# A change to a kernel

A Trainium2 kernel in Tile. Each change is traced through the code before it is run; then its result is given, and at the end why.

## The inputs

From the reference program:

~~~python
D_MODEL = 1024
BATCH = 1
SEQ = 512
DEPTH = 2
N_HEADS = 16
N_KV_HEADS = 4
HEAD_DIM = 64
GROUP = N_HEADS // N_KV_HEADS
ATTN_WIDTH = N_HEADS * HEAD_DIM
KV_WIDTH = N_KV_HEADS * HEAD_DIM
WINDOW = 128
BLOCK = 128
ATTN_IN = 2 * ATTN_WIDTH + 2 * KV_WIDTH
POOL_WIDTH = D_MODEL
POOL_WINDOWS = (2, 4, 8, 16)
N_POOL_GROUPS = len(POOL_WINDOWS)
POOL_GC = POOL_WIDTH // N_POOL_GROUPS
POOL_IN = 2 * POOL_WIDTH
N_MIXERS = 2
N_A = (DEPTH + 1) // 2
N_B = DEPTH // 2
EPS = 1e-6
CHUNK = 64
Q_BLOCK = 128
ROPE_THETA = 10000.0
SB_HEAD_DIM = 64
SB_WIDTH = D_MODEL // 2
SB_HEADS = SB_WIDTH // SB_HEAD_DIM
DF_HEAD_DIM = 64
DF_WIDTH = D_MODEL - SB_WIDTH
DF_HEADS = DF_WIDTH // (2 * DF_HEAD_DIM)
MIX_WIDTH = SB_WIDTH + DF_WIDTH
PROJ_WIDTH = 3 * SB_WIDTH + 3 * DF_WIDTH
D_FF = 4 * D_MODEL
_drawn_inputs = setup_inputs
def setup_inputs(seed=0):
    out = dict(first_inputs(seed))
    for name, value in second_inputs(seed + 1).items():
        if name != "x":
            out[name + "_2"] = value
    return out
def setup_inputs(seed=0):
    import zlib
    import numpy as np
    out = dict(_drawn_inputs(seed))
    spreads = {}
    factors = {'attn_sinks': 8.0,
     'attn_norm_2': 4.056,
     'subln_norm_2': 7.766,
     'lam_q2_2': 8.0,
     'mlp_norm_2': 3.682,
     'final_norm_2': 2.845}
    for name, (base, spread) in spreads.items():
        noise = np.random.default_rng([zlib.crc32(name.encode()), seed]).standard_normal(out[name].shape)
        drawn = base * np.exp(spread * noise) if base else spread * noise
        out[name] = __import__('jax').numpy.asarray(drawn.astype(out[name].dtype))
    for name, factor in factors.items():
        out[name] = (out[name] * factor).astype(out[name].dtype)
    return out
~~~

## The kernel

This version passes the check below.

~~~python
import math
from contextlib import ExitStack, contextmanager
import concourse.bass as bass
import concourse.tile as tile
from concourse import mybir
from concourse._compat import with_exitstack
F32 = mybir.dt.float32
F32R = mybir.dt.float32r
AF = mybir.ActivationFunctionType
ALU = mybir.AluOpType
PSUM = bass.MemoryType.PSUM
KEPT = ("wst", "whi", "wlo", "t", "ev", "ssa", "sh", "sl", "rstd")
P = 128
NT = 5
S = 512
KT = 8
EPS = 1e-6
DEPTH = 2
POOL_WINDOWS = (2, 4, 8, 16)
LAM_INIT = [0.8 - 0.6 * math.exp(-0.3 * l) for l in range(DEPTH)]
C_NORM = 0
C_FINAL = 16
C_ATTN = 24
C_MLP = 40
C_FNORM = 56
C_SCALE = 64
C_SUBLN = 72
N_COLS = 74
@with_exitstack
def two_blocks_kernel(ctx: ExitStack, tc: tile.TileContext, a, out):
    nc = tc.nc
    ctr = [0]
    cp = ctx.enter_context(tc.tile_pool(name="cp", bufs=1))
    sp_ = ctx.enter_context(tc.tile_pool(name="sp", bufs=2))
    pp = ctx.enter_context(tc.tile_pool(name="pp", bufs=1, space=PSUM))
    where = {}
    @contextmanager
    def phase(name, *tags):
        with tc.tile_pool(name=name, bufs=1, reuse_waits="tile") as pool:
            old = dict(where)
            where.update({t: pool for t in tags or (None,)})
            yield
            where.clear()
            where.update(old)
    def sb(shape, dt, tag, bufs):
        ctr[0] += 1
        pool = sp_ if tag in KEPT or tag[:2] in ("xh", "xl") else where.get(tag) or where[None]
        return pool.tile(shape, dt, tag=tag, name=f"{tag}_{ctr[0]}", bufs=bufs)
    def const(shape, dt, tag):
        return cp.tile(shape, dt, tag=tag, name=tag)
    def bank(tag, bufs, shape=(P, 512)):
        ctr[0] += 1
        return pp.tile(list(shape), F32, tag=tag, name=f"{tag}_{ctr[0]}", bufs=bufs)
    def f32(ap):
        return ap.bitcast(F32)
    def mm(o, l, r, start, stop):
        nc.tensor.matmul(o, lhsT=l, rhs=r, start=start, stop=stop, skip_group_check=True)
    def weights(src, nk=KT):
        with tc.high_priority():
            st = sb([P, KT, P], F32, "wst", 2)
            nc.sync.dma_start(st[:, :nk, :], src)
            hi = sb([P, KT, P], F32R, "whi", 3)
            nc.scalar.activation(hi[:, :nk, :], st[:, :nk, :], AF.Copy)
            lo = sb([P, KT, P], F32R, "wlo", 3)
            nc.vector.tensor_sub(lo[:, :nk, :], st[:, :nk, :], f32(hi[:, :nk, :]))
        return hi, lo
    def lin(src, xh, xl):
        nk = len(xh)
        hi, lo = weights(src, nk)
        ps = bank("lin", 2)
        for k in range(nk):
            mm(ps, hi[:, k, :], xh[k], k == 0, False)
            mm(ps, hi[:, k, :], xl[k], False, False)
            mm(ps, lo[:, k, :], xh[k], False, k == nk - 1)
        return ps
    x = []
    def hold_x(name, src):
        ctr[0] += 1
        pool = tc.alloc_tile_pool(name=name, bufs=1, side="right", reuse_waits="tile")
        x.clear()
        for k in range(KT):
            t = pool.tile([P, S], F32, tag=f"x{k}", name=f"{name}_{k}")
            (nc.scalar if k % 2 else nc.gpsimd).dma_start(t, src[k])
            x.append(t)
        return pool
    dpool = ctx.enter_context(tc.tile_pool(name="dram", bufs=1, space=bass.MemoryType.DRAM))
    def rows(v):
        return [v[k * P:(k + 1) * P, :] for k in range(KT)]
    def spill(k, kept):
        t = dpool.tile([P, S], F32, tag=f"xd{len(kept)}_{ctr[0]}", name=f"xd{len(kept)}_{ctr[0]}")
        nc.gpsimd.dma_start(t, x[k])
        kept.append(t)
    xpool = hold_x("x_in", rows(a["x"]))
    par = const([P, N_COLS], F32, "par")
    nc.scalar.dma_start(par, a["par"])
    sinks = const([P, 16], F32, "sinks")
    nc.scalar.dma_start(sinks, a["sinks"])
    lamv = sb([P, DEPTH * 4, 64], F32, "t", NT)
    nc.gpsimd.dma_start(lamv, a["lamv"])
    sq = const([P, 4, P], F32, "sq")
    nc.gpsimd.dma_start(sq, a["sq"])
    ident = sq[:, 0, :]
    sqr = const([P, 3, P], F32R, "sqr")
    nc.vector.tensor_copy(sqr, sq[:, 1:4, :])
    ones, ntri, nones = sqr[:, 0, :], sqr[:, 1, :], sqr[:, 2, :]
    msb = const([P, P], F32, "msb")
    nc.gpsimd.dma_start(msb, a["msb"])
    inv = const([P, 4, 16], F32, "inv")
    nc.gpsimd.dma_start(inv, a["inv"])
    one = const([P, 1], F32, "one")
    nc.vector.memset(one, 1.0)
    zero = const([P, 1], F32, "zero")
    nc.vector.memset(zero, 0.0)
    nsinks = const([P, 16], F32, "nsinks")
    nc.vector.tensor_scalar(nsinks, sinks, -1.0, None, op0=ALU.mult)
    hscale = const([P, 8], F32, "hscale")
    nc.vector.tensor_scalar(hscale, par[:, C_SCALE:C_SCALE + 8], 0.5, None, op0=ALU.mult)
    gsub = const([P, DEPTH], F32, "gsub")
    for l in range(DEPTH):
        nc.vector.tensor_scalar(gsub[:, l:l + 1], par[:, C_SUBLN + l:C_SUBLN + l + 1],
                                1.0 - LAM_INIT[l], None, op0=ALU.mult)
    nlam = const([P, DEPTH], F32, "nlam")
    ldot = const([P, DEPTH * 2], F32, "ldot")
    for l in range(DEPTH):
        for m in range(2):
            j = sb([P, S], F32, "t", NT)[:, 0:64]
            nc.vector.tensor_tensor_reduce(
                out=j, in0=lamv[:, l * 4 + 2 * m, :], in1=lamv[:, l * 4 + 2 * m + 1, :],
                scale=1.0, scalar=0.0, op0=ALU.mult, op1=ALU.add,
                accum_out=ldot[:, l * 2 + m:l * 2 + m + 1])
    lexp = const([P, DEPTH * 2], F32, "lexp")
    nc.scalar.activation(lexp, ldot, AF.Exp)
    for l in range(DEPTH):
        nc.vector.scalar_tensor_tensor(nlam[:, l:l + 1], lexp[:, 2 * l + 1:2 * l + 2], -LAM_INIT[l],
                                       lexp[:, 2 * l:2 * l + 1], op0=ALU.add, op1=ALU.subtract)
    def split(src, tagh, tagl, bufs, shape, hi_eng=None, lo_eng=None):
        bh, bl = bufs if isinstance(bufs, tuple) else (bufs, bufs)
        h = sb(shape, F32R, tagh, bh)
        if hi_eng is None or hi_eng is nc.scalar:
            nc.scalar.activation(h, src, AF.Copy)
        else:
            hi_eng.tensor_copy(h, src)
        lo = sb(shape, F32R, tagl, bl)
        (lo_eng or nc.vector).tensor_sub(lo, src, f32(h))
        return h, lo
    class Norm:
        def __init__(self):
            self.h, self.l, self.acc = [], [], {}
        def square(self, key, k, src):
            if k == 0:
                self.acc[key] = sb([P, S], F32, "ssa", 1) if key == "a" else sb([P, S], F32, "t", NT)
                self.last = nc.scalar.activation(self.acc[key], src, AF.Square)
            else:
                t = sb([P, S], F32, "t", NT)
                self.last = nc.scalar.activation(t, src, AF.Square)
                e = nc.vector if k >= KT - 2 else nc.gpsimd
                e.tensor_add(self.acc[key], self.acc[key], t)
        def scaled(self, k, src, gcol):
            h = sb([P, S], F32R, f"xh{k}", 1)
            nc.scalar.activation(h, src, AF.Copy, scale=gcol)
            lo = sb([P, S], F32R, f"xl{k}", 1)
            nc.vector.scalar_tensor_tensor(lo, src, gcol, f32(h), op0=ALU.mult, op1=ALU.subtract)
            self.h.append(h)
            self.l.append(lo)
        def total(self, key):
            return colsum(self.acc[key])
    def colsum(src):
        h, lo = split(src, "sh", "sl", 1, [P, S])
        ps = bank("tr", 1)
        mm(ps, ones, h, True, False)
        mm(ps, ones, lo, False, True)
        return ps
    nosync = mybir.DependencyInfo(mybir.DependencyClass.NoSync, mybir.DependencyReason.DATA)
    acts = {}
    def order(later, earlier):
        tc.add_manual_dep(later.ins, earlier.ins.name, nosync, reason="table")
    def exp_ln_table(after):
        load = nc.scalar.preload_act_table_set("natural_log_exp_and_others")
        if after is not None:
            order(load, after)
        acts["load"] = load
    def rsqrt(v, tag, bufs=2):
        y = sb([P, S], F32, "t", NT)
        ln = nc.scalar.activation(y, v, AF.Ln)
        if "load" in acts:
            order(ln, acts.pop("load"))
        nc.scalar.activation(y, y, AF.Exp, scale=-0.5)
        b = sb([P, S], F32, "t", NT)
        nc.scalar.activation(b, y, AF.Square)
        nc.vector.scalar_tensor_tensor(b, b, -0.5, v, op0=ALU.mult, op1=ALU.mult)
        r = sb([P, S], F32, tag, bufs)
        nc.vector.scalar_tensor_tensor(r, b, 1.5, y, op0=ALU.add, op1=ALU.mult)
        return r
    def rstd(ps, n, tag="rstd", bufs=2):
        v = sb([P, S], F32, "t", NT)
        nc.vector.tensor_scalar(v, ps, 1.0 / n, EPS, op0=ALU.mult, op1=ALU.add)
        return rsqrt(v, tag, bufs)
    def evac(ps, r, tag="ev", bufs=4):
        t = sb([P, S], F32, tag, bufs)
        nc.vector.tensor_mul(t, ps, r)
        return t
    def stack(src, p0, tag, bufs):
        o0 = 64 - p0
        t = sb([P, S], F32R, tag, bufs)
        nc.scalar.activation(t[p0:p0 + 64, :], src[p0:p0 + 64, :], AF.Copy)
        nc.vector.tensor_sub(t[o0:o0 + 64, :], src[p0:p0 + 64, :], f32(t[p0:p0 + 64, :]))
        return t
    def doubled(src, p0, tagh, tagl, bufs):
        o0 = 64 - p0
        h = sb([P, S], F32R, tagh, bufs)
        lo = sb([P, S], F32R, tagl, bufs)
        s = src[p0:p0 + 64, :]
        nc.scalar.activation(h[p0:p0 + 64, :], s, AF.Copy)
        nc.scalar.activation(h[o0:o0 + 64, :], s, AF.Copy)
        nc.vector.tensor_sub(lo[p0:p0 + 64, :], s, f32(h[p0:p0 + 64, :]))
        nc.vector.tensor_sub(lo[o0:o0 + 64, :], s, f32(h[p0:p0 + 64, :]))
        return h, lo
    def to_tokens(src):
        ps = bank("tr", 1, (P, 4, P))
        for b in range(4):
            nc.tensor.transpose(ps[:, b, :], src[:, b * P:(b + 1) * P], ident)
        return ps
    def v_pair(src, tag, bufs):
        ps = to_tokens(src)
        res = []
        for h in range(2):
            t = sb([P, 4, P], F32R, tag, bufs)
            nc.scalar.activation(t[:, :, 0:64], ps[:, :, h * 64:h * 64 + 64], AF.Copy)
            nc.vector.tensor_sub(t[:, :, 64:128], ps[:, :, h * 64:h * 64 + 64], f32(t[:, :, 0:64]))
            res.append(t)
        return res
    def silu2(z):
        t = sb([P, S], F32, "at", 4)
        nc.scalar.activation(t, z, AF.Tanh, scale=0.5)
        nc.vector.scalar_tensor_tensor(t, t, 1.0, z, op0=ALU.add, op1=ALU.mult)
        return t
    def add_to_x(k, ps):
        nc.vector.tensor_add(x[k], x[k], ps)
    def norm_into(col, after=None):
        n = Norm()
        def prep(k):
            if col is not None:
                n.scaled(k, x[k], par[:, col + k:col + k + 1])
            n.square("a", k, x[k])
        return n, prep
    def out_half(w, half, th, tl, after=None):
        for j in range(KT):
            add_to_x(j, lin(w[j][:, half * 4:half * 4 + 4, :], th[half * 4:half * 4 + 4],
                            tl[half * 4:half * 4 + 4]))
            if after is not None:
                after(j)
    def swa_block(g, n, Q, kh, kl, v, O, mswa):
        nk = 1 if n == 0 else 2
        w = nk * P
        k0 = (n + 1) * P - w
        negm = sb([P, 4], F32, "negm", 3)
        den = sb([P, 4], F32, "den", 3)
        pt = sb([P, 4, 256], F32, "p", 2)
        for pr in range(2):
            ps = bank("sc", 3, (P, 2, 256))
            for e in range(2):
                q = Q[2 * pr + e][:, n * P:(n + 1) * P]
                mm(ps[:, e, :w], q, kh[:, k0:k0 + w], True, False)
                mm(ps[:, e, :w], q, kl[:, k0:k0 + w], False, True)
            for e in range(2):
                j = 2 * pr + e
                nc.vector.tensor_tensor_reduce(
                    out=pt[:, j, :w], in0=ps[:, e, :w], in1=mswa[:, 256 - w:], scale=-0.125,
                    scalar=nsinks[:, 4 * g + j:4 * g + j + 1], op0=ALU.add, op1=ALU.min,
                    accum_out=negm[:, j:j + 1])
        for j in range(4):
            nc.scalar.activation(pt[:, j, :w], pt[:, j, :w], AF.Exp, scale=-1.0,
                                 bias=negm[:, j:j + 1], accum_out=den[:, j:j + 1])
        es = sb([P, 4], F32, "es", 3)
        nc.vector.tensor_add(es, sinks[:, 4 * g:4 * g + 4], negm)
        nc.scalar.activation(es, es, AF.Exp)
        nc.vector.tensor_add(den, den, es)
        nc.vector.reciprocal(den, den)
        for j in range(4):
            e = nc.vector if j % 2 else nc.gpsimd
            e.tensor_scalar(pt[:, j, :w], pt[:, j, :w], den[:, j:j + 1], None, op0=ALU.mult)
        pv = bank("pv", 2)
        for b in range(nk):
            tr = bank("tr", 1)
            for j in range(4):
                nc.tensor.transpose(tr[:, j * P:(j + 1) * P], pt[:, j, b * P:(b + 1) * P], ident)
            h, lo = split(tr, "pth", "ptl", 2, [P, S])
            vb = v[:, n - nk + 1 + b, :]
            mm(pv, vb, h, b == 0, False)
            mm(pv, vb, lo, False, b == nk - 1)
        pv4 = pv.rearrange("p (t e q) -> p t e q", t=2, e=2)
        tmp = sb([P, 2, P], F32, "pvt", 2)
        nc.scalar.activation(tmp[0:64], pv4[64:128, :, 0, :], AF.Copy)
        nc.scalar.activation(tmp[64:128], pv4[0:64, :, 1, :], AF.Copy)
        c = slice(n * P, (n + 1) * P)
        nc.vector.tensor_add(O[0:64, :, c], pv4[0:64, :, 0, :], tmp[0:64])
        nc.vector.tensor_add(O[64:128, :, c], pv4[64:128, :, 1, :], tmp[64:128])
    def swa_layer(nrm, r, prep):
        win = a["attn_in"]
        oh, ol = [], []
        with phase("swa"):
            mswa = sb([P, 256], F32, "mswa", 1)
            nc.gpsimd.dma_start(mswa, a["mswa"])
            for i in range(2):
                kf = evac(lin(win[8 + i], nrm.h, nrm.l), r)
                K = [doubled(kf, p0, "pkh", "pkl", 4) for p0 in (0, 64)]
                V = v_pair(evac(lin(win[10 + i], nrm.h, nrm.l), r), "v", 4)
                for g in (2 * i, 2 * i + 1):
                    Q = []
                    for t in range(2):
                        qf = evac(lin(win[2 * g + t], nrm.h, nrm.l), r)
                        Q += [stack(qf, p0, "qs", 8) for p0 in (0, 64)]
                    O = sb([P, 2, S], F32, "o", 2)
                    for n in range(4):
                        swa_block(g, n, Q, *K[g % 2], V[g % 2], O, mswa)
                    for t in range(2):
                        A = silu2(evac(lin(win[12 + 2 * g + t], nrm.h, nrm.l), r))
                        og = sb([P, S], F32, "at", 4)
                        nc.vector.scalar_tensor_tensor(og, O[:, t, :], 0.5, A, op0=ALU.mult, op1=ALU.mult)
                        h, lo = split(og, "uh", "ul", 8, [P, S])
                        oh.append(h)
                        ol.append(lo)
        yield
        out_half(a["attn_out"], 0, oh, ol)
        out_half(a["attn_out"], 1, oh, ol, prep)
    def pool_layer(nrm, r, after):
        pin = a["pool_in"]
        oh, ol = [], []
        mixw = None
        for g in range(4):
            w = POOL_WINDOWS[g]
            th, tl = [], []
            for i in range(2):
                ps = lin(pin[2 * g + i], nrm.h, nrm.l)
                u = sb([P, 16 + S], F32, "u", 2)
                nc.gpsimd.memset(u[:, 0:16], 0.0)
                nc.vector.tensor_mul(u[:, 16:], ps, r)
                s, sh, c = u, 1, 0
                while sh < w:
                    t = sb([P, 16 + S], F32, "ws", 3)
                    c += sh
                    nc.gpsimd.tensor_add(t[:, c:], s[:, c:], s[:, c - sh:16 + S - sh])
                    s = t
                    sh *= 2
                pz = sb([P, S], F32, "at", 4)
                nc.vector.scalar_tensor_tensor(pz, s[:, 16:], 1.0 / w, u[:, 16:],
                                               op0=ALU.mult, op1=ALU.subtract)
                e = sb([P, 16], F32, "pe", 2)
                nc.vector.tensor_mul(e, s[:, 16:32], inv[:, g, :])
                nc.vector.tensor_sub(pz[:, 0:16], e, u[:, 16:32])
                h, lo = split(pz, "pth", "ptl", 4, [P, S])
                th.append(h)
                tl.append(lo)
            A = [silu2(evac(lin(pin[8 + 2 * g + i], nrm.h, nrm.l), r)) for i in range(2)]
            if g % 2 == 0:
                mixw = weights(a["mix"][g // 2])
            for d in range(2):
                ps = bank("lin", 2)
                for k in range(2):
                    c = (g % 2) * 4 + d * 2 + k
                    mm(ps, mixw[0][:, c, :], th[k], k == 0, False)
                    mm(ps, mixw[0][:, c, :], tl[k], False, False)
                    mm(ps, mixw[1][:, c, :], th[k], False, k == 1)
                og = sb([P, S], F32, "at", 4)
                f = 2 * g + d
                nc.vector.scalar_tensor_tensor(og, ps, hscale[:, f:f + 1], A[d], op0=ALU.mult, op1=ALU.mult)
                h, lo = split(og, "uh", "ul", 8, [P, S])
                oh.append(h)
                ol.append(lo)
        for k in range(KT):
            add_to_x(k, lin(a["pool_out"][k], oh, ol))
            after(k)
    def sb_head(KS, QH, QL, vt, p0, O):
        sph, spl, wh, wl = {}, {}, {}, {}
        for kt in range(3, -1, -1):
            c0 = kt * P
            n = S - c0
            yield
            z = bank("sc", 3)
            kb = KS[:, c0:c0 + P]
            mm(z[:, :n], kb, QH[:, c0:], True, False)
            mm(z[:, :n], kb, QL[:, c0:], False, False)
            nc.vector.tensor_add(z[:, :P], z[:, :P], msb)
            t = sb([P, S], F32, "at", 5)
            nc.scalar.activation(t[:, :n], z[:, :n], AF.Abs)
            nc.scalar.activation(t[:, :n], t[:, :n], AF.Exp, scale=-1.0)
            nc.scalar.activation(t[:, :n], t[:, :n], AF.Ln, bias=one)
            nc.vector.scalar_tensor_tensor(t[:, :n], z[:, :n], 0.0, t[:, :n], op0=ALU.max, op1=ALU.add)
            sph[kt], spl[kt] = split(t[:, :n], f"sph{kt}", f"spl{kt}", 2, [P, n], hi_eng=nc.vector)
            mm(z[:, :n], ntri, sph[kt], False, False)
            mm(z[:, :n], ntri, spl[kt], False, kt == 3)
            for k2 in range(kt + 1, 4):
                o = (k2 - kt) * P
                mm(z[:, o:n], nones, sph[k2], False, False)
                mm(z[:, o:n], nones, spl[k2], False, k2 == 3)
            wt = sb([P, S], F32, "at", 5)
            nc.scalar.activation(wt[:, :n], z[:, :n], AF.Exp)
            wh[kt], wl[kt] = split(wt[:, :n], f"wh{kt}", f"wl{kt}", 2, [P, n])
        pv = bank("pv", 2)
        for kt in range(4):
            mm(pv[:, kt * P:], vt[:, kt, :], wh[kt], kt == 0, False)
            mm(pv[:, kt * P:], vt[:, kt, :], wl[kt], False, kt == 3)
        tmp = sb([P, S], F32, "at", 5)
        o0 = 64 - p0
        nc.scalar.activation(tmp[p0:p0 + 64], pv[o0:o0 + 64], AF.Copy)
        nc.vector.tensor_add(O[p0:p0 + 64], pv[p0:p0 + 64], tmp[p0:p0 + 64])
    def roped(ps, cs):
        r = sb([P, S], F32, "at", 3)
        for q in range(4):
            s0 = (q ^ 1) * 32
            nc.scalar.activation(r[q * 32:q * 32 + 32], ps[s0:s0 + 32], AF.Copy)
        t = evac(ps, cs[:, 0, :])
        nc.gpsimd.tensor_mul(r, r, cs[:, 1, :])
        nc.vector.tensor_add(t, t, r)
        return t
    def df_head(KS, QH, QL, vh, vl, mdf, l):
        pth = sb([P, 4, S], F32R, "dph", 1)
        ptl = sb([P, 4, S], F32R, "dpl", 1)
        for qt in range(4):
            n = (qt + 1) * P
            negm = sb([P, 2], F32, "dnm", 3)
            den = sb([P, 2], F32, "dden", 3)
            e2 = sb([P, 2, S], F32, "p", 2)
            for m in range(2):
                ps = bank("sc", 3)
                mm(ps[:, :n], QH[m][:, qt * P:(qt + 1) * P], KS[m][:, :n], True, False)
                mm(ps[:, :n], QL[m][:, qt * P:(qt + 1) * P], KS[m][:, :n], False, True)
                nc.vector.tensor_tensor_reduce(
                    out=e2[:, m, :n], in0=ps[:, :n], in1=mdf[:, S - n:], scale=-0.125, scalar=3.0e38,
                    op0=ALU.add, op1=ALU.min, accum_out=negm[:, m:m + 1])
                nc.scalar.activation(e2[:, m, :n], e2[:, m, :n], AF.Exp, scale=-1.0,
                                     bias=negm[:, m:m + 1], accum_out=den[:, m:m + 1])
            nc.vector.reciprocal(den, den)
            nc.vector.tensor_mul(den[:, 1:2], den[:, 1:2], nlam[:, l:l + 1])
            nc.vector.tensor_scalar(e2[:, 1, :n], e2[:, 1, :n], den[:, 1:2], None, op0=ALU.mult)
            nc.vector.scalar_tensor_tensor(e2[:, 0, :n], e2[:, 0, :n], den[:, 0:1], e2[:, 1, :n],
                                           op0=ALU.mult, op1=ALU.add)
            tr = bank("tr", 1, (P, 4, P))
            for kt in range(qt + 1):
                nc.tensor.transpose(tr[:, kt, :], e2[:, 0, kt * P:(kt + 1) * P], ident)
            c = slice(qt * P, (qt + 1) * P)
            nc.scalar.activation(pth[:, 0:qt + 1, c], tr[:, 0:qt + 1, :], AF.Copy)
            nc.vector.tensor_sub(ptl[:, 0:qt + 1, c], tr[:, 0:qt + 1, :], f32(pth[:, 0:qt + 1, c]))
        pv = bank("pv", 2)
        for kt in range(4):
            c0 = kt * P
            mm(pv[:, c0:], vh[:, kt, :], pth[:, kt, c0:], kt == 0, False)
            mm(pv[:, c0:], vh[:, kt, :], ptl[:, kt, c0:], False, False)
            mm(pv[:, c0:], vl[:, kt, :], pth[:, kt, c0:], False, kt == 3)
        sq_ = sb([P, S], F32, "at", 3)
        nc.scalar.activation(sq_, pv, AF.Square)
        r = rstd(colsum(sq_), P, "at", 3)
        o = sb([P, S], F32, "at", 3)
        nc.vector.scalar_tensor_tensor(o, pv, gsub[:, l:l + 1], r, op0=ALU.mult, op1=ALU.mult)
        return split(o, "dh", "dl", 4, [P, S])
    def together(*gens):
        gens = list(gens)
        while gens:
            gens = [g for g in gens if next(g, gens) is not gens]
    def mixer_layer(l, nrm, r, prep):
        w2 = a["w_in2"][l]
        xh, xl = nrm.h, nrm.l
        oh, ol = [], []
        with phase(f"sb{l}"):
            r8 = sb([P, S], F32, "r8", 1)
            nc.vector.tensor_scalar(r8, r, 0.125, None, op0=ALU.mult)
            for i in range(4):
                vv = v_pair(evac(lin(w2[8 + i], xh, xl), r), "v", 4)
                kf = evac(lin(w2[4 + i], xh, xl), r)
                KS = [stack(kf, p0, "qs", 4) for p0 in (0, 64)]
                qf = evac(lin(w2[i], xh, xl), r8)
                QQ = [doubled(qf, p0, "pkh", "pkl", 4) for p0 in (0, 64)]
                O = sb([P, S], F32, "o", 2)
                together(*[sb_head(KS[h], QQ[h][0], QQ[h][1], vv[h], h * 64, O) for h in range(2)])
                h, lo = split(O, "uh", "ul", 4, [P, S])
                oh.append(h)
                ol.append(lo)
        yield
        with phase(f"df{l}"):
            mdf = sb([P, S], F32, "mdf", 1)
            nc.gpsimd.dma_start(mdf, a["mdf"])
            cs = sb([P, 2, S], F32, "cs", 1)
            nc.gpsimd.dma_start(cs, a["rope"])
            for j in range(2):
                nc.gpsimd.tensor_mul(cs[:, j, :], cs[:, j, :], r)
            for i in range(4):
                kf = roped(lin(w2[16 + i], xh, xl), cs)
                KS = [stack(kf, p0, "qs", 3) for p0 in (0, 64)]
                qf = roped(lin(w2[12 + i], xh, xl), cs)
                QQ = [doubled(qf, p0, "pkh", "pkl", 3) for p0 in (0, 64)]
                tr = to_tokens(evac(lin(w2[20 + i], xh, xl), r))
                vh, vl = split(tr, "v", "vl", (2, 2), [P, 4, P])
                h, lo = df_head(KS, [q[0] for q in QQ], [q[1] for q in QQ], vh, vl, mdf, l)
                oh.append(h)
                ol.append(lo)
            out_half(a["w_o2"][l], 0, oh, ol)
            out_half(a["w_o2"][l], 1, oh, ol, prep)
    def ff_layer(l, nrm, r, after):
        def ff1(c, j, U):
            ps = lin(a["w_ff1"][l][8 * c + j], nrm.h, nrm.l)
            t = sb([P, S], F32, "ev", 4)
            nc.vector.scalar_tensor_tensor(t, ps, 0.0, r, op0=ALU.max, op1=ALU.mult)
            h = sb([P, S], F32R, "uh", 11)
            nc.scalar.activation(h, t, AF.Square)
            t2 = sb([P, S], F32, "ev", 4)
            nc.gpsimd.tensor_mul(t2, t, t)
            lo = sb([P, S], F32R, "ul", 11)
            nc.vector.tensor_sub(lo, t2, f32(h))
            U.append((h, lo))
        U = []
        for j in range(KT):
            ff1(0, j, U)
        for c in range(4):
            Un = []
            if c < 3:
                ff1(c + 1, 0, Un)
            for j in range(KT):
                add_to_x(j, lin(a["w_ff2"][l][c][j], [u[0] for u in U], [u[1] for u in U]))
                if c == 3:
                    after(j)
            if c < 3:
                for j in range(1, KT):
                    ff1(c + 1, j, Un)
            U = Un
    exp_ln_table(None)
    nrm, prep = norm_into(C_NORM)
    for k in range(KT):
        prep(k)
    r = rstd(nrm.total("a"), 1024)
    xpool.release()
    with phase("swa_out", "uh", "ul"):
        nxt, prep = norm_into(C_NORM + 8)
        g = swa_layer(nrm, r, prep)
        next(g)
        xpool = hold_x("x_in2", rows(a["x"]))
        next(g, None)
    nrm = nxt
    exp_ln_table(nrm.last)
    r = rstd(nrm.total("a"), 1024)
    nxt = Norm()
    def boundary(k):
        nxt.square("a", k, x[k])
        nc.gpsimd.tensor_scalar(x[k], x[k], par[:, C_FINAL + k:C_FINAL + k + 1], None, op0=ALU.mult)
        nxt.scaled(k, x[k], par[:, C_ATTN + k:C_ATTN + k + 1])
        nxt.square("b", k, x[k])
    with phase("pool"):
        pool_layer(nrm, r, boundary)
    nrm = nxt
    exp_ln_table(nrm.last)
    rf = rstd(nrm.total("a"), 1024)
    v2 = sb([P, S], F32, "t", NT)
    nc.scalar.activation(v2, rf, AF.Square)
    nc.vector.scalar_tensor_tensor(v2, nrm.total("b"), 1.0 / 1024, v2, op0=ALU.mult, op1=ALU.mult)
    nc.vector.tensor_scalar(v2, v2, EPS, None, op0=ALU.add)
    r2 = rsqrt(v2, "t", NT)
    r = sb([P, S], F32, "rstd", 2)
    nc.vector.tensor_mul(r, r2, rf)
    xd = []
    for k in range(KT):
        nc.gpsimd.tensor_mul(x[k], x[k], rf)
        spill(k, xd)
    for l in range(DEPTH):
        xpool.release()
        with phase(f"mix{l}", "uh", "ul"):
            nxt, prep = norm_into(C_MLP + 8 * l)
            g = mixer_layer(l, nrm, r, prep)
            next(g)
            xpool = hold_x(f"xm{l}", xd)
            next(g, None)
        nrm = nxt
        r = rstd(nrm.total("a"), 1024)
        xd = []
        with phase(f"ff{l}"):
            nxt, prep = norm_into(C_ATTN + 8 if l == 0 else None)
            def after(k):
                prep(k)
                if l == 0:
                    spill(k, xd)
            ff_layer(l, nrm, r, after)
        nrm = nxt
        r = rstd(nrm.total("a"), 1024)
    for k in range(KT):
        o = sb([P, S], F32, "ev", 4)
        nc.vector.scalar_tensor_tensor(o, x[k], par[:, C_FNORM + k:C_FNORM + k + 1], r,
                                       op0=ALU.mult, op1=ALU.mult)
        (nc.sync, nc.scalar, nc.gpsimd)[k % 3].dma_start(out[k * P:(k + 1) * P, :], o)
    xpool.release()
def _constants():
    import numpy as np
    i = np.arange(P)
    sq = np.zeros((P, 4, P), np.float32)
    sq[:, 0, :] = np.eye(P)
    sq[:, 1, :] = 1.0
    sq[:, 2, :] = np.where(i[:, None] >= i[None, :], -1.0, 0.0)
    sq[:, 3, :] = -1.0
    kj = np.arange(256)
    diff = i[:, None] + P - kj[None, :]
    mswa = np.where((diff >= 0) & (diff < P), 0.0, -1.0e30).astype(np.float32)
    mdf = np.zeros((P, S), np.float32)
    mdf[0:64, S - 64:] = -1.0e30
    msb = np.where(i[:, None] < i[None, :], 0.0, -1.0e30).astype(np.float32)
    fr = np.float32(1.0) / np.float32(10000.0) ** (np.arange(0, 64, 2, dtype=np.float32) / np.float32(64))
    ang = np.arange(S, dtype=np.float32)[None, :] * fr.astype(np.float32)[:, None]
    cos = np.cos(ang.astype(np.float64)).astype(np.float32)
    sin = np.sin(ang.astype(np.float64)).astype(np.float32)
    rope = np.stack([np.concatenate([cos] * 4), np.concatenate([-sin, sin, -sin, sin])], axis=1)
    inv = np.zeros((P, 4, 16), np.float32)
    for g, w in enumerate(POOL_WINDOWS):
        inv[:, g, :] = (1.0 / np.minimum(np.arange(1, 17), w))[None, :]
    return {"sq": sq, "mswa": mswa, "mdf": mdf, "msb": msb,
            "rope": np.ascontiguousarray(rope, dtype=np.float32), "inv": inv}
def kernel(x, norm_g, attn_w_in, attn_sinks, attn_w_out, pool_w_in, pool_w_mix, pool_scale,
           pool_w_out, final_g, w_in_2, w_o_2, attn_norm_2, subln_norm_2, lam_q1_2, lam_k1_2,
           lam_q2_2, lam_k2_2, mlp_norm_2, w_ff1_2, w_ff2_2, final_norm_2):
    import numpy as np
    import concourse.bacc as bacc
    from concourse.bass_utils import run_bass_kernel_spmd
    def tiles(w):
        w = np.asarray(w)
        k, f = w.shape
        return np.ascontiguousarray(w.reshape(k // P, P, f // P, P).transpose(2, 1, 0, 3))
    def cols(v):
        return np.asarray(v).reshape(-1, P).T
    arrays = dict(_constants())
    arrays["x"] = np.ascontiguousarray(np.asarray(x)[0].T)
    arrays["attn_in"] = tiles(attn_w_in[0])
    arrays["attn_out"] = tiles(attn_w_out[0])
    arrays["pool_in"] = tiles(pool_w_in[0])
    arrays["mix"] = np.ascontiguousarray(
        np.asarray(pool_w_mix)[0].reshape(2, 2, 2, P, 2, P).transpose(0, 3, 1, 4, 2, 5).reshape(2, P, 8, P))
    arrays["pool_out"] = tiles(pool_w_out[0])
    arrays["w_in2"] = np.stack([tiles(w_in_2[l]) for l in range(DEPTH)])
    arrays["w_o2"] = np.stack([tiles(w_o_2[l]) for l in range(DEPTH)])
    arrays["w_ff1"] = np.stack([tiles(w_ff1_2[l]) for l in range(DEPTH)])
    arrays["w_ff2"] = np.stack([
        np.stack([tiles(w_ff2_2[l][c * 1024:(c + 1) * 1024]) for c in range(4)]) for l in range(DEPTH)])
    arrays["par"] = np.ascontiguousarray(np.concatenate(
        [cols(norm_g), cols(final_g), cols(attn_norm_2), cols(mlp_norm_2), cols(final_norm_2),
         cols(pool_scale), cols(subln_norm_2)], axis=1))
    arrays["sinks"] = np.ascontiguousarray(np.broadcast_to(np.asarray(attn_sinks), (P, 16)))
    lam = np.stack([np.asarray(v) for v in (lam_q1_2, lam_k1_2, lam_q2_2, lam_k2_2)], axis=1).reshape(1, 8, 64)
    arrays["lamv"] = np.ascontiguousarray(np.broadcast_to(lam, (P, 8, 64)))
    nc = bacc.Bacc("TRN2", target_bir_lowering=False, num_devices=1)
    feeds, aps = {}, {}
    for name, v in arrays.items():
        feeds[f"in_{name}_dram"] = v
        aps[name] = nc.dram_tensor(f"in_{name}_dram", v.shape, mybir.dt.from_np(v.dtype),
                                   kind="ExternalInput").ap()
    out = nc.dram_tensor("out_0_dram", (1024, S), F32, kind="ExternalOutput").ap()
    with tile.TileContext(nc) as tc:
        two_blocks_kernel(tc, aps, out)
    r = run_bass_kernel_spmd(nc, [feeds], core_ids=[0])
    return np.ascontiguousarray(r.results[0]["out_0_dram"].T)[None]
~~~

## The check

Each version is built for the chip and then run in the instruction-level simulator with its race detector on. The run must end, and the outputs must be finite and agree with the reference within bounds. A version can fail by a data race, a semaphore race, a deadlock, NaN or inf, wrong values, a read of memory that it has not written, or a refusal by the build. The simulator fills memory that was never written with NaN and refuses most reads of bytes that still belong to an earlier tile. Tile gives a tile its slot at its first write; tiles of one tag take their slots in the order in which the code first writes them, while other ready work may be reordered; a deadlock over slots is found when the kernel is built.

## Change 1, to the kernel above

~~~diff
--- before.py
+++ after.py
@@ -230,7 +230,7 @@
             res.append(t)
         return res
     def silu2(z):
-        t = sb([P, S], F32, "at", 4)
+        t = sb([P, S], F32, "tnh", 2)
         nc.scalar.activation(t, z, AF.Tanh, scale=0.5)
         nc.vector.scalar_tensor_tensor(t, t, 1.0, z, op0=ALU.add, op1=ALU.mult)
         return t
@@ -315,7 +315,7 @@
                         swa_block(g, n, Q, *K[g % 2], V[g % 2], O, mswa)
                     for t in range(2):
                         A = silu2(evac(lin(win[12 + 2 * g + t], nrm.h, nrm.l), r))
-                        og = sb([P, S], F32, "at", 4)
+                        og = sb([P, S], F32, "og", 2)
                         nc.vector.scalar_tensor_tensor(og, O[:, t, :], 0.5, A, op0=ALU.mult, op1=ALU.mult)
                         h, lo = split(og, "uh", "ul", 8, [P, S])
                         oh.append(h)
@@ -342,7 +342,7 @@
                     nc.gpsimd.tensor_add(t[:, c:], s[:, c:], s[:, c - sh:16 + S - sh])
                     s = t
                     sh *= 2
-                pz = sb([P, S], F32, "at", 4)
+                pz = sb([P, S], F32, "pz", 2)
                 nc.vector.scalar_tensor_tensor(pz, s[:, 16:], 1.0 / w, u[:, 16:],
                                                op0=ALU.mult, op1=ALU.subtract)
                 e = sb([P, 16], F32, "pe", 2)
@@ -361,7 +361,7 @@
                     mm(ps, mixw[0][:, c, :], th[k], k == 0, False)
                     mm(ps, mixw[0][:, c, :], tl[k], False, False)
                     mm(ps, mixw[1][:, c, :], th[k], False, k == 1)
-                og = sb([P, S], F32, "at", 4)
+                og = sb([P, S], F32, "og", 2)
                 f = 2 * g + d
                 nc.vector.scalar_tensor_tensor(og, ps, hscale[:, f:f + 1], A[d], op0=ALU.mult, op1=ALU.mult)
                 h, lo = split(og, "uh", "ul", 8, [P, S])
@@ -381,7 +381,7 @@
             mm(z[:, :n], kb, QH[:, c0:], True, False)
             mm(z[:, :n], kb, QL[:, c0:], False, False)
             nc.vector.tensor_add(z[:, :P], z[:, :P], msb)
-            t = sb([P, S], F32, "at", 5)
+            t = sb([P, S], F32, "sbt", 3)
             nc.scalar.activation(t[:, :n], z[:, :n], AF.Abs)
             nc.scalar.activation(t[:, :n], t[:, :n], AF.Exp, scale=-1.0)
             nc.scalar.activation(t[:, :n], t[:, :n], AF.Ln, bias=one)
@@ -393,19 +393,19 @@
                 o = (k2 - kt) * P
                 mm(z[:, o:n], nones, sph[k2], False, False)
                 mm(z[:, o:n], nones, spl[k2], False, k2 == 3)
-            wt = sb([P, S], F32, "at", 5)
+            wt = sb([P, S], F32, "sbw", 2)
             nc.scalar.activation(wt[:, :n], z[:, :n], AF.Exp)
             wh[kt], wl[kt] = split(wt[:, :n], f"wh{kt}", f"wl{kt}", 2, [P, n])
         pv = bank("pv", 2)
         for kt in range(4):
             mm(pv[:, kt * P:], vt[:, kt, :], wh[kt], kt == 0, False)
             mm(pv[:, kt * P:], vt[:, kt, :], wl[kt], False, kt == 3)
-        tmp = sb([P, S], F32, "at", 5)
+        tmp = sb([P, S], F32, "sbo", 1)
         o0 = 64 - p0
         nc.scalar.activation(tmp[p0:p0 + 64], pv[o0:o0 + 64], AF.Copy)
         nc.vector.tensor_add(O[p0:p0 + 64], pv[p0:p0 + 64], tmp[p0:p0 + 64])
     def roped(ps, cs):
-        r = sb([P, S], F32, "at", 3)
+        r = sb([P, S], F32, "rot", 1)
         for q in range(4):
             s0 = (q ^ 1) * 32
             nc.scalar.activation(r[q * 32:q * 32 + 32], ps[s0:s0 + 32], AF.Copy)
@@ -447,10 +447,10 @@
             mm(pv[:, c0:], vh[:, kt, :], pth[:, kt, c0:], kt == 0, False)
             mm(pv[:, c0:], vh[:, kt, :], ptl[:, kt, c0:], False, False)
             mm(pv[:, c0:], vl[:, kt, :], pth[:, kt, c0:], False, kt == 3)
-        sq_ = sb([P, S], F32, "at", 3)
+        sq_ = sb([P, S], F32, "dsq", 1)
         nc.scalar.activation(sq_, pv, AF.Square)
-        r = rstd(colsum(sq_), P, "at", 3)
-        o = sb([P, S], F32, "at", 3)
+        r = rstd(colsum(sq_), P, "dsq", 1)
+        o = sb([P, S], F32, "dsq", 1)
         nc.vector.scalar_tensor_tensor(o, pv, gsub[:, l:l + 1], r, op0=ALU.mult, op1=ALU.mult)
         return split(o, "dh", "dl", 4, [P, S])
     def together(*gens):
~~~

### Trace

1. Hunks in order.
 - `silu2`: `t` moves from "at" (4) to "tnh" (2).
 - `swa_layer`: `og` moves from "at" (4) to "og" (2).
 - `pool_layer`: `pz` moves from "at" (4) to "pz" (2).
 - `pool_layer`: `og` moves from "at" (4) to "og" (2).
 - `sb_head`: `t` moves from "at" (5) to "sbt" (3).
 - `sb_head`: `wt` goes to "sbw" (2) and `tmp` to "sbo" (1).
 - `roped`: `r` moves from "at" (3) to "rot" (1).
 - `df_head`: `sq_`, the `r` from `rstd` and `o` all go to "dsq" with 1 slot.
 - Every tile stays [128, 512] F32, 2048 bytes per partition. No PSUM bank, index, shape, engine or arithmetic line changes.

2. Routing of the new names. `sb` sends a tag to `sp_` only if it is in `KEPT` or begins with "xh"/"xl". None of tnh, og, pz, sbt, sbw, sbo, rot, dsq does. Each then takes `where.get(tag) or where[None]`. Phases "swa", "pool", "sb{l}" and "df{l}" each set `None`, and every changed line runs inside one of them. The pool therefore exists for each name.

3. "tnh" in swa. Per t, `silu2` writes `t` by Tanh, rewrites it in place, and the `og` line reads it as `A`. Trip t=0 takes slot 0, t=1 slot 1, and the next group's t=0 needs slot 0, whose last reader is the `og` multiply of trip 0. That reader comes before the third first write and needs nothing later.

4. "tnh" in pool. `A = [silu2(...) for i in range(2)]` holds two tiles at once: slots 0 and 1. Their readers are the two `og` lines for d=0 and d=1, and no third "tnh" is written before both. Group 1's first `silu2` waits for group 0's d=0 `og`. Those `og` lines read `ps` from "lin" and write "og" slots. Does "og" with 2 slots block them? Each `og` is read only by `split(og, "uh", "ul", 8, ...)`, directly after it. With 8 trips of the d line over the phase and 8 "uh"/"ul" slots, `split` finds its slots free. This chain drains.

5. "pz", 2 slots. Its writers are the multiply-subtract and the `pz[:, 0:16]` patch; its readers are the two instructions of `split(pz, "pth", "ptl", 4, ...)`. i=0 takes slot 0, i=1 slot 1; group 1, i=0 waits for the first split. That split needs pth/ptl slots, 4 each: group 0 uses 0-1, group 1 uses 2-3, group 2 waits for group 0's mix matmuls, which are earlier in program order. No pz release depends on a later pz.

6. "sbt", 3 slots, two heads alternated by `together`. In one turn from `yield` to `yield`, a head writes `t`, splits it into sph/spl, writes `wt` and splits that. The kt=3 turns use sbt 0 (head 0) and 1 (head 1), kt=2 uses 2 and then 0. The last reader of each `t` is the `tensor_sub` in its own turn. The two "sbw" tiles likewise end with their own split. The slots of `sph{kt}`, two per kt, serve one tile per head and stay live until the last `nones` matmul of that head. The next pair i+1 waits for matmuls already written. The order is acyclic.

7. "sbo", 1 slot. Head 0's `tmp` is written by the Copy and read by the `O` add; head 1's Copy waits for that add. The add writes `O[0:64]`, in tag "o", already held, and does not need head 1's `tmp`. It closes at the cost of serialising.

8. "rot", 1 slot. In `roped`, four Copies write `r`, `nc.gpsimd.tensor_mul(r, r, cs[:, 1, :])` updates it, and `nc.vector.tensor_add(t, t, r)` ends it. The query call's Copies wait for the key call's add. `t` is an "ev" tile with 4 slots. No cycle.

9. Space in the sb phase, the tightest, in bytes per partition.
 - `sp_`: wst 8192, whi 12288, wlo 12288, t 10240, ev 8192, ssa+sh+sl 6144, rstd 4096, xh/xl 32768; sum 94208.
 - `cp`: about 5000.
 - uh/ul in "mix{l}": 16384.
 - sb pool: r8 2048, v/qs/pkh/pkl 32768, o 4096, sph/spl/wh/wl 4 × 10240 = 40960, new names 6 × 2048 = 12288; sum 92160.
 - `x` is released by `xpool.release()`.

 Total is near 207752. The Trainium skill, in "SBUF — State Buffer", gives about 208 KiB usable, 212992 bytes. It fits. The pool phase grows 4 KiB to about 188000, and df shrinks from 3 "at" slots to 2 tiles.

10. "dsq", 1 slot, first handover. `sq_` is written by `nc.scalar.activation(sq_, pv, AF.Square)`. `colsum(sq_)` reads it in `split(src, "sh", "sl", 1, ...)`: a Copy and a subtract. Then `rstd` makes `v` in "t", and `rsqrt` makes `y` and `b` in "t"; the "dsq" tile is first written only by the last line, `nc.vector.scalar_tensor_tensor(r, b, 1.5, y, ...)`. It waits for the readers of `sq_`, both earlier and independent of `r`. This handover works.

11. "dsq", second handover. `o = sb([P, S], F32, "dsq", 1)` and then `nc.vector.scalar_tensor_tensor(o, pv, gsub[:, l:l + 1], r, ...)`. That instruction is the first write of `o`, so it needs the single slot. The slot is held by `r`. Who is the last reader of `r`? The same instruction, through its `in1` operand. The release of `r` depends on all its accessors, this one included. Hence the instruction needs a slot that is freed only after it has run. With the former 3 slots, `sq_`, `r` and `o` sat in separate slots.

12. Can another slot or route rescue it? `sb` passes `bufs=1`, and `where[None]` is the "df{l}" pool; no other tile of this tag is involved. The names `r` and `o` are different tiles, so this is not an in-place update of one tile. Reordering of ready work cannot help: the cycle has a single member. It is met in the first `df_head` call, l=0, i=0, and on every schedule.

13. Weighing. Steps 3 to 8 leave serialisation only, and step 9 leaves room. The certain fault is step 11: a slot wait on itself, which should be found when the kernel is built, before any value is computed. The forecast is a deadlock over the single "dsq" slot.

Verdict before the run: it deadlocks (chance of passing: 3 in 100).

### Result

The version deadlocked.

~~~text
DeadlockException: Deadlock detected!
Tile dsq_1183_5229 (needed by I-5230, InstTensorScalarPtr from kernel.py::454) is waiting for a slot of tag 'dsq' of pool 'df0' (bufs=1); all of that tag's slots are held by dsq_1182_5227.
Tile p_1292_5692 (needed by I-5696, InstCustomDveAnt from kernel.py::428) is waiting for a slot of tag 'p' of pool 'df0' (bufs=2); all of that tag's slots are held by p_1280_5649, p_1286_5670.
Tile sc_1300_5721 (needed by I-5722, InstMatmult from kernel.py::57) is waiting for a slot of tag 'sc' of pool 'pp' (bufs=3); all of that tag's slots are held by sc_1293_5693, sc_1294_5698, sc_1299_5716.
Tile whi_1432_6287 (needed by I-6288, InstActivation from kernel.py::63) is waiting for a slot of tag 'whi' of pool 'sp' (bufs=3); all of that tag's slots are held by whi_1411_6207, whi_1418_6233, whi_1425_6260.
Tile wst_1445_6339 (needed by I-6340, InstDMACopy from kernel.py::61) is waiting for a slot of tag 'wst' of pool 'sp' (bufs=2); all of that tag's slots are held by wst_1431_6285, wst_1438_6312.
If the tiles on a line above must be live at the same time, raise bufs= for their tag or give some of them another tag.
  line 650, in kernel: with tile.TileContext(nc) as tc:
~~~

## Trying a fix

Step 11 found it. dsq_1183_5229 is `o`, first written by I-5230; dsq_1182_5227 is `r`, read by that same instruction through `in1`, and it holds the only slot (bufs=1). The "p", "sc", "whi" and "wst" waits likely follow. `o` needs a slot apart from `r`.

~~~diff
--- before.py
+++ after.py
@@ -451,5 +451,5 @@
         nc.scalar.activation(sq_, pv, AF.Square)
         r = rstd(colsum(sq_), P, "dsq", 1)
-        o = sb([P, S], F32, "dsq", 1)
+        o = sb([P, S], F32, "dso", 1)
         nc.vector.scalar_tensor_tensor(o, pv, gsub[:, l:l + 1], r, op0=ALU.mult, op1=ALU.mult)
         return split(o, "dh", "dl", 4, [P, S])
~~~

`o` can now be written while `r` is live. Its "dso" slot is freed by its own split, whose four "dh" and "dl" slots suffice for four heads. `r` is then released for the next head's `sq_`. Space in "df{l}" returns to the three tiles, 6144 bytes, that the passing kernel gave "at". A second slot fault behind this one is the remaining risk, chiefly around "rot"; its order looks acyclic, so a pass is likely. Chance of passing: 95 in 100.

The patched version passed the check.

The run confirms that `o` in tag "dso" ends the self-wait and that space and the other new tags hold together, though none of their hunks ran alone; the patched version was not run on a chip. The patch cures the fault and gives up only the sharing of one "dsq" slot by all three tiles. One slot per tag still makes the next head's `sq_` wait for this head's `r`. The printed code shows no other place to mend.

## Why change 1 failed

The rule is Tile's: a tile takes its slot at its first write, and a slot is released only after all accessors of its holder. An instruction that first writes one tile of a one-slot tag and reads the holder waits for itself. In the kernel before the change, "at" with 3 slots kept `r` and `o` apart.

On a chip. The build stops while the instructions are being ordered, so no program exists and nothing reaches a chip.

The trace in hindsight. The forecast was right, and step 11 decided it. Step 9 is false in "Space in the sb phase, the tightest". Its own sum of 207752 bytes recounts, but by the same method df comes to about 209800 (94208 + 5000 + 16384 for `x` + 16384 for uh/ul + 77824), and swa to about 208800. Both stay below 212992, and so does df in the patched version, at about 211850. Step 6 says sph slots "stay live until the last `nones` matmul of that head"; `sph[0]` is last read by an `ntri` matmul, and no `nones` matmul reads it. Step 7 calls the "o" tile "already held" at head 0's add; nothing writes `O` before that add, so the add is its first write and takes the slot there. The two "o" slots leave room for it, and the step's conclusion stands. The pass of the patched version settles the doubts over the other new tags and over space.

To carry over. When tiles that shared a multi-slot tag are moved to a tag with one slot, check each instruction whose output is the first write of a new tile of that tag: none of its inputs may be the tile that holds the slot, and no other use of that holder may depend on this first write.
